# A change to a kernel

A Trainium2 kernel in Tile. Each change is traced through the code before it is run; then its result is given, and at the end why.

## The inputs

From the reference program:

~~~python
D_MODEL = 1024
BATCH = 1
SEQ = 256
DEPTH = 1
HEAD_DIM = 64
N_HEADS_A = D_MODEL // (2 * HEAD_DIM)
N_HEADS_B = D_MODEL // (2 * HEAD_DIM)
WIDTH_A = N_HEADS_A * HEAD_DIM
WIDTH_B = N_HEADS_B * HEAD_DIM
MIX_WIDTH = WIDTH_A + WIDTH_B
N_IDX_HEADS = 8
IDX_DIM = 64
TOPK_MAX = 256
D_FF = 2816
N_BUCKETS = 32
MAX_DISTANCE = 128
SPARSE_BLOCK = 32
SB_BLOCK = 128
N_SUBLAYERS = 3
N_MOD = 3 * N_SUBLAYERS
EPS = 1e-6
IN_SIZES = [WIDTH_A, WIDTH_A, WIDTH_A, N_IDX_HEADS * IDX_DIM, IDX_DIM, N_IDX_HEADS,
            WIDTH_B, WIDTH_B, WIDTH_B]
IN_COLS = sum(IN_SIZES)
IN_SPLITS = list(np.cumsum(IN_SIZES)[:-1])
DEPTH_2 = 2
N_A = DEPTH_2 // 2
N_B = DEPTH_2 - N_A
DIFF_HEADS = 8
DIFF_HEAD_DIM = 64
DIFF_V_DIM = 2 * DIFF_HEAD_DIM
DIFF_QK_WIDTH = DIFF_HEADS * 2 * DIFF_HEAD_DIM
DIFF_V_WIDTH = DIFF_HEADS * DIFF_V_DIM
MLA_HEADS = 8
MLA_NOPE = 128
MLA_ROPE = 64
MLA_V = 128
Q_LORA = 384
KV_LORA = 256
D_FF_2 = 4 * D_MODEL
ROPE_THETA = 10000.0
SUBLN_EPS = 1e-5
def setup_inputs(seed=0):
    out = dict(first_inputs(seed))
    for name, value in second_inputs(seed + 1).items():
        if name != "x":
            out[name + "_2"] = value
    return out
def setup_inputs(seed=0):
    import zlib
    import numpy as np
    out = dict(_drawn_inputs(seed))
    spreads = {}
    factors = {'g_out_b': 3.159,
     'attn_norm_g_2': 3.169,
     'lambda_q2_2': 8.0,
     'lambda_k2_2': 6.884,
     'subln_g_2': 4.569,
     'kv_in_norm_g_2': 8.0,
     'kv_norm_g_2': 8.0,
     'q_norm_g_2': 8.0,
     'mlp_norm_g_2': 2.743,
     'final_norm_g_2': 7.879,
     'lambda_q1_2': 6.194,
     'lambda_k1_2': 3.055}
    for name, (base, spread) in spreads.items():
        noise = np.random.default_rng([zlib.crc32(name.encode()), seed]).standard_normal(out[name].shape)
        drawn = base * np.exp(spread * noise) if base else spread * noise
        out[name] = __import__('jax').numpy.asarray(drawn.astype(out[name].dtype))
    for name, factor in factors.items():
        out[name] = (out[name] * factor).astype(out[name].dtype)
    return out
~~~

## The kernel

This version passes the check below. Parts that the changes do not touch are left out, as marked.

~~~python
import math
from contextlib import ExitStack
import numpy as np
import concourse.bass as bass
import concourse.tile as tile
from concourse import mybir
from concourse._compat import with_exitstack
F32 = mybir.dt.float32
F32R = mybir.dt.float32r
BF16 = mybir.dt.bfloat16
AF = mybir.ActivationFunctionType
ALU = mybir.AluOpType
PSUM = bass.MemoryType.PSUM
DRAM = bass.MemoryType.DRAM
P = 128
S = 256
D = 1024
KD = D // P
NFF = 2816 // P
NFF2 = 4096 // P
NEG = -1.0e30
TAKEN = -3.0e38
TOPK = 64
EPS = 1e-6
SUBLN_EPS = 1e-5
LAMBDA_INIT = 0.8 - 0.6 * math.exp(-0.0)
WI_SCALE = 512.0 ** -0.5
MLA_SCALE = 192.0 ** -0.5
BIASW = 384
NR = 7
NW = 10
AHEAD = NR - 2
RAWC = 1024
GRP = 4
M0 = 7
SPARE = (3, 0)
C_C = 0
C_GPRE = 8
C_GOUTA = 32
C_GOUTB = 36
C_ATT = 40
C_MLP = 56
C_KVIN = 72
C_KV = 80
C_QN = 82
C_SUB = 85
C_KIDX = 86
C_BADA = 87
NCOLS = 160
K_ID = 0
K_CM = 128
K_SM = 256
K_L = 384
K_ROPE = 512
NCONST = 768
def ffn_seq(M, start, grp):
    ops, d = [], 0
    for m in range(start, M):
        ops.append(("up", m))
        for _ in range(2 if m > start or not start else 0):
            if d < min(m, M - grp):
                ops.append(("dn", d))
                d += 1
    while d < M - grp:
        ops.append(("dn", d))
        d += 1
    return ops
def plan():
    out = []
    def ffn(f, start, ada):
        ada = list(ada)
        n = 0
        for op, m in ffn_seq(NFF, start, GRP) + [("dn", m) for m in range(NFF - GRP, NFF)]:
            keys = [("g", f, m), ("u", f, m)] if op == "up" else [("d", f, m)]
            for key in keys:
                out.append((key, 1024))
                n += 1
                if ada and n % 2 == 0:
                    out.append((ada.pop(0), 1024))
        assert not ada
    def mlp(l):
        for op, m in ffn_seq(NFF2, 0, GRP) + [("dn", m) for m in range(NFF2 - GRP, NFF2)]:
            out.append((("up" if op == "up" else "dn", l, m), 1024))
    def chunk(j):
        return [("ada", j, k) for k in range(8)]
    for k in range(9):
# ... lines 87 to 99 left out
    mix += [(("wout", k), 1024) for k in range(8)]
    ada = chunk(5) + chunk(6) + chunk(7)
    for i, p in enumerate(mix):
        out.append(p)
        if i >= 10 and ada:
            out.append((ada.pop(0), 1024))
    ffn(1, 0, chunk(8))
    for part in ("qk0", "v0", "qk1", "qk2", "v1", "qk3"):
        for q in range(4):
            out.append((("d" + part[:-1], int(part[-1]), q), 1024))
    for k in range(8):
        out.append((("woa", k), 1024))
    mlp(0)
    for q in range(4):
        out.append((("wdkv", q), 640))
    for q in range(4):
        out.append((("wdq", q), 768))
# ... lines 117 to 130 left out
def stream_offsets():
    off, res = 0, []
    for key, n in plan():
        res.append((key, n, off))
        off += P * n
    return res, off
def pack_stream(a):
# ... lines 138 to 142 left out
    o_qa, o_ka, o_va, o_qi, o_ki, _, o_qb, o_kb, o_vb = offs[:9]
    def ktiles(w):
        return w.reshape(w.shape[0] // P, P, w.shape[1]).transpose(1, 0, 2)
    def piece(key):
        n = key[0]
        if n == "ad0":
            _, k, q = key
            w = a["w_ada"][0][512 * q:512 * q + 512]
            w = np.concatenate([w[:, P * k:P * k + P], w[:, D + P * k:D + P * k + P]], axis=1)
        elif n == "s0":
            _, k, q = key
            w = a["w_ffn_up" if q else "w_ffn_gate"][0, 0][P * k:P * k + P, :M0 * P]
        elif n == "ada":
            _, j, k = key
            w = a["w_ada"][0][P * k:P * k + P, 1024 * j:1024 * j + 1024]
        elif n in ("g", "u"):
            w = a["w_ffn_gate" if n == "g" else "w_ffn_up"][0, key[1]][:, P * key[2]:P * key[2] + P]
        elif n == "d":
            w = a["w_ffn_down"][0, key[1]][P * key[2]:P * key[2] + P]
        elif n == "kiva":
            r = slice(P * key[1], P * key[1] + P)
            w = np.concatenate([w_in[r, o_ki:o_ki + 72], w_in[r, o_va:o_va + 512]], axis=1)
        elif n in ("qi", "qa", "ka", "qb", "kb"):
            o = {"qi": o_qi, "qa": o_qa, "ka": o_ka, "qb": o_qb, "kb": o_kb}[n] + P * key[1]
            w = w_in[:, o:o + P]
# ... lines 168 to 188 left out
        elif n in ("uqr", "uqn"):
# ... lines 190 to 196 left out
        elif n in ("ukvv", "ukn"):
# ... lines 198 to 208 left out
    for key, n, off in items:
        out[off:off + P * n].reshape(P, n)[:] = piece(key)
    return out
def pack_cols(a):
    def col(v):
        return v.reshape(-1, P).T
    out = np.zeros((P, NCOLS), np.float32)
    kidx = a["g_kidx"].reshape(64)
    for o, v in ((C_C, a["c"]), (C_GPRE, a["g_pre"]), (C_GOUTA, a["g_out_a"]), (C_GOUTB, a["g_out_b"]),
                 (C_ATT, a["attn_norm_g_2"]), (C_MLP, a["mlp_norm_g_2"]), (C_KVIN, a["kv_in_norm_g_2"]),
                 (C_KV, a["kv_norm_g_2"]), (C_QN, a["q_norm_g_2"]), (C_SUB, a["subln_g_2"]),
                 (C_KIDX, np.concatenate([kidx, kidx])), (C_BADA, a["b_ada"])):
        v = col(np.ascontiguousarray(v))
        out[:, o:o + v.shape[1]] = v
    return out
# ... lines 224 to 238 left out
def pack_onehot():
    u = np.arange(BIASW)
    n = np.maximum(255 - u, 0)
    nf = np.maximum(n, 1).astype(np.float32)
    large = 16 + (np.log(nf / np.float32(16)) / np.float32(math.log(8.0)) * np.float32(16)).astype(np.int32)
    b = np.where(n < 16, n, np.minimum(large, 31))
    return (np.arange(32)[:, None] == b[None, :]).astype(np.float32)
@with_exitstack
def model_kernel(ctx, tc, x, stream, cols, const, rows, bada, relb, onehot, out):
    nc = tc.nc
    act, dve, pool, pe = nc.scalar, nc.vector, nc.gpsimd, nc.tensor
    cp = ctx.enter_context(tc.tile_pool(name="cp", bufs=1))
    rawp = ctx.enter_context(tc.tile_pool(name="rawp", bufs=4))
    whp = ctx.enter_context(tc.tile_pool(name="whp", bufs=NR))
    wlp = ctx.enter_context(tc.tile_pool(name="wlp", bufs=NR))
    bigp = ctx.enter_context(tc.tile_pool(name="bigp", bufs=6))
    wk = ctx.enter_context(tc.tile_pool(name="wk", bufs=2))
    sm = ctx.enter_context(tc.tile_pool(name="sm", bufs=24))
    dp = ctx.enter_context(tc.tile_pool(name="dp", bufs=1, space=DRAM))
    accp = ctx.enter_context(tc.tile_pool(name="accp", bufs=4, space=PSUM))
    mmp = ctx.enter_context(tc.tile_pool(name="mmp", bufs=4, space=PSUM))
    ctx.enter_context(tc.manual_schedule())
    def big(dt, name):
        return bigp.tile([P, 8, S], dt, tag="big", name=name)
    def w1k(name):
        return wk.tile([P, D], F32, tag="w1k", name=name, bufs=5)
    def w512(name):
        return wk.tile([P, 512], F32, tag="w512", name=name, bufs=NW)
    def w256(name):
        return wk.tile([P, S], F32, tag="w256", name=name, bufs=8)
    def w128(name):
        return wk.tile([P, P], F32, tag="w128", name=name, bufs=4)
    def fhl():
        fh = wk.tile([P, S], F32R, tag="fh", name="fh", bufs=GRP + 1)
        fl = wk.tile([P, S], F32R, tag="fl", name="fl", bufs=GRP + 1)
        return fh, fl
    def junk(n):
        return wk.tile([P, 512], BF16, tag="junk", name="junk", bufs=1)[:, 0:n]
    def small(n=1):
        return sm.tile([P, 8], F32, tag="sm", name="sm")[:, 0:n]
    def abank():
        return accp.tile([P, 512], F32, tag="acc", name="acc")
    def bank():
        return mmp.tile([P, 512], F32, tag="mm", name="mm")
    def new_n():
        return big(F32R, "nh"), big(F32R, "nl")
    def new_acc():
        return [[abank() for _ in range(2)] for _ in range(2)]
    def tk(t):
        return slice(t * P, (t + 1) * P)
    cl = cp.tile([P, NCOLS], F32, name="cl")
    nc.sync.dma_start(cl, cols)
    h = [cp.tile([P, D], F32, name=f"h{t}") for t in range(2)]
    nc.sync.dma_start(h[0], x[tk(0), :])
    kc = cp.tile([P, NCONST], F32, name="kc")
    nc.scalar.dma_start(kc, const)
    nc.scalar.dma_start(h[1], x[tk(1), :])
    lamin = cp.tile([P, S], F32, name="lamin")
# ... lines 297 to 300 left out
    ones = cp.tile([P, P], F32, name="ones")
    pool.memset(ones, 1.0)
    nones = cp.tile([P, P], F32, name="nones")
    pool.memset(nones, -1.0)
    nhalf = cp.tile([P, 4], F32, name="nhalf")
    pool.memset(nhalf, -0.5)
    identb = cp.tile([P, P], BF16, name="identb")
    cmaskb = cp.tile([P, P], BF16, name="cmaskb")
    smaskb = cp.tile([P, P], BF16, name="smaskb")
    items, _ = stream_offsets()
    st = {"i": 0, "w": 0, "rel": 0, "lo": "dve"}
# ... lines 312 to 315 left out
    def load(key, n, off):
        raw = w1k("raw0") if key[0] == "ad0" else rawp.tile([P, RAWC], F32, tag="raw", name="raw")
        nc.sync.dma_start(raw[:, 0:n], stream[off:off + P * n].rearrange("(p w) -> p w", p=P))
        return raw[:, 0:n]
# ... lines 320 to 333 left out
        _, j, k = key
# ... lines 335 to 343 left out
    def pump_one():
        key, n, off = items[st["i"]]
        raw = load(key, n, off)
        st["i"] += 1
        if key[0] in ("ada", "ad0"):
# ... lines 349 to 354 left out
        else:
            wh = whp.tile([P, RAWC], F32R, tag="wh", name="wh")
            wl = wlp.tile([P, RAWC], F32R, tag="wl", name="wl")
# ... lines 358 to 366 left out
    def extra():
        return sum(i >= st["rel"] for i in spared)
    def pump(ahead=AHEAD):
        while st["i"] < len(items):
            if items[st["i"]][0][0] not in ("ada", "ad0") and st["w"] >= st["rel"] + ahead + extra():
                if not spare or ahead < NR:
                    break
            pump_one()
    def weights(*key):
        while key not in tiles:
            pump_one()
        return tiles[key]
    pending = []
    def tick(rate=2):
        for g in list(bg):
            if next(g, StopIteration) is StopIteration:
                bg.remove(g)
        while pending and rate and pending[0][0]():
            g = pending.pop(0)[1]
            next(g)
            bg.append(g)
            rate -= 1
        pump()
    def begin(g):
        if next(g, StopIteration) is not StopIteration:
            bg.append(g)
    def done(rate=2):
        st["rel"] += 1
        tick(rate)
    def mm(o, l, r, start=False):
        pe.matmul(o, l, r, start=start, stop=True, skip_group_check=True)
    def mode_a(o, w, c0, n, k, first):
        (wh, wl), (nh, nl) = w, n
        mm(o, wh[:, c0:c0 + P], nh[:, k, :], start=first)
        mm(o, wh[:, c0:c0 + P], nl[:, k, :])
        mm(o, wl[:, c0:c0 + P], nh[:, k, :])
    def mode_b(os, xh, xl, w, c0, N, first):
        wh, wl = w
        for j, o in enumerate(os):
            mm(o, xh, wh[:, c0 + j * N:c0 + j * N + N], start=first)
        for j, o in enumerate(os):
            mm(o, xh, wl[:, c0 + j * N:c0 + j * N + N])
        for j, o in enumerate(os):
            mm(o, xl, wh[:, c0 + j * N:c0 + j * N + N])
    def down(acc, x_, w, first):
        for t in range(2):
            mode_b(acc[t], x_[0][:, tk(t)], x_[1][:, tk(t)], w, 0, 512, first)
    class Tail:
        def __init__(self, acc, ws, xs, nspare=0):
            self.acc, self.ws, self.xs, self.first = acc, ws, xs, False
            spare.extend(big(F32R, "spare") for _ in range(nspare))
            pump(NR)
        def go(self, t, nn, part=None):
            for j in (range(len(self.ws)) if part is None else part):
                x_ = self.xs[j]
                wh, wl = self.ws[j]
                c = slice(512 * nn, 512 * nn + 512)
                o = self.acc[t][nn]
                mm(o, x_[0][:, tk(t)], wh[:, c], start=self.first and j == 0)
                mm(o, x_[0][:, tk(t)], wl[:, c])
                mm(o, x_[1][:, tk(t)], wh[:, c])
                if t == 1 and nn == 1:
                    st["rel"] += 1
    def rsqrt(o, v):
        pool.tensor_tensor(o, v, nhalf[:, 0:v.shape[-1]], op=ALU.pow)
    def square_sum(p_, n, acc_, scale=None):
        act.activation(junk(p_.shape[-1]), p_, AF.Square, scale=1.0 / math.sqrt(n) if scale is None else scale,
                       accum_out=acc_)
    def inv_rms(ss, eps=EPS):
        v = small()
        if ss.shape[-1] == 2:
            dve.tensor_scalar(v, ss[:, 0:1], ss[:, 1:2], eps, op0=ALU.add, op1=ALU.add)
        else:
            dve.tensor_scalar(v, ss, eps, None, op0=ALU.add)
        r = small()
        rsqrt(r, v)
        return r
    def rms_of(parts, n, eps=EPS):
        ss = small(len(parts))
        for i, p_ in enumerate(parts):
            square_sum(p_, n, ss[:, i:i + 1])
        return inv_rms(ss, eps)
    def half(t, i):
        return h[t][:, i * 512:(i + 1) * 512]
    def transposes(src, n):
        tp = bank()
        for j in range(n):
            pe.transpose(tp[:, j * P:(j + 1) * P], src[:, j * P:(j + 1) * P], ident)
        return tp
    def gsplit(dh, dl, tp, g):
        act.activation(dh, tp, AF.Copy, scale=g)
        dve.scalar_tensor_tensor(dl, tp, g, dh.bitcast(F32), op0=ALU.mult, op1=ALU.subtract)
    def gsplits(dh, dl, tp, gcol):
        nb = dh.shape[1]
        for j in range(nb):
            act.activation(dh[:, j, :], tp[:, j * P:(j + 1) * P], AF.Copy, scale=cl[:, gcol + j:gcol + j + 1])
        for j in range(nb):
            dve.scalar_tensor_tensor(dl[:, j, :], tp[:, j * P:(j + 1) * P], cl[:, gcol + j:gcol + j + 1],
                                     dh[:, j, :].bitcast(F32), op0=ALU.mult, op1=ALU.subtract)
    def mod(i, hf, tp, on_act):
        y2 = w512("y2").rearrange("p (a b) -> p a b", a=4)
        for j in range(4):
            k = 4 * hf + j
            a, b = ac_a[:, i, k:k + 1], ac_b[:, i, k:k + 1]
            if on_act:
                act.activation(y2[:, j, :], tp[:, j * P:(j + 1) * P], AF.Identity, scale=a, bias=b)
            else:
                dve.tensor_scalar(y2[:, j, :], tp[:, j * P:(j + 1) * P], a, b, op0=ALU.mult, op1=ALU.add)
        return y2
    def evac_gain(n, t, hf, tp, gcol):
        gsplits(n[0][:, 4 * hf:4 * hf + 4, tk(t)], n[1][:, 4 * hf:4 * hf + 4, tk(t)], tp, gcol + 4 * hf)
    class Post:
        def __init__(self, acc, G, t):
            self.acc, self.G, self.t = acc[t], G, t
            self.ss, self.u = small(2), [None, None]
        def sq(self, nn):
            square_sum(self.acc[nn], D, self.ss[:, nn:nn + 1])
        def u_(self, nn):
            self.u[nn] = w512("u")
            dve.tensor_tensor(self.u[nn], self.acc[nn], self.G[:, nn * 512:(nn + 1) * 512], op=ALU.mult)
        def a(self, nn):
            self.sq(nn)
            self.u_(nn)
        def b(self):
            self.r = inv_rms(self.ss)
        def c(self, nn):
            hs = half(self.t, nn)
            dve.scalar_tensor_tensor(hs, self.u[nn], self.r, hs, op0=ALU.mult, op1=ALU.add)
    class Pre1:
        def __init__(self, i, n, t):
            self.i, self.n, self.t, self.ss = i, n, t, small(2)
            self.y, self.tp = [None, None], [None, None]
        def stat(self, hf):
            square_sum(half(self.t, hf), D, self.ss[:, hf:hf + 1])
        def r_(self):
            self.r = inv_rms(self.ss)
        def yy(self, hf):
            self.y[hf] = w512("y")
            if hf:
                act.activation(self.y[hf], half(self.t, hf), AF.Copy, scale=self.r)
            else:
                dve.tensor_scalar(self.y[hf], half(self.t, hf), self.r, None, op0=ALU.mult)
        def T(self, hf):
            self.tp[hf] = transposes(self.y[hf], 4)
        def M(self):
            self.y2 = [mod(self.i, hf, self.tp[hf], hf == 1) for hf in range(2)]
        def E(self, hf, eng):
            dh, dl = (x_[:, 4 * hf:4 * hf + 4, tk(self.t)] for x_ in self.n)
            act.activation(dh, self.y2[hf], AF.Copy)
            eng.tensor_tensor(dl, self.y2[hf], dh.bitcast(F32), op=ALU.subtract)
    def enter_block1(tail, acc, G, i, n, mid):
        p0, p1 = Post(acc, G, 0), Post(acc, G, 1)
        q0, q1 = Pre1(i, n, 0), Pre1(i, n, 1)
        tail.go(0, 0)
        p0.a(0)
        tail.go(0, 1)
        p0.sq(1)
        p0.b()
        p0.u_(1)
        p0.c(0)
        q0.stat(0)
        p0.c(1)
        q0.stat(1)
        q0.r_()
        tail.go(1, 0)
        q0.yy(0)
        q0.yy(1)
        p1.a(0)
        tail.go(1, 1)
        q0.T(0)
        q0.T(1)
        p1.sq(1)
        p1.b()
        q0.M()
        q0.E(0, pool)
        q0.E(1, dve)
        p1.u_(1)
        p1.c(0)
        q1.stat(0)
        p1.c(1)
        q1.stat(1)
        q1.r_()
        mid()
        q1.yy(0)
        q1.yy(1)
        q1.T(0)
        q1.T(1)
        q1.M()
        q1.E(0, pool)
        q1.E(1, dve)
    def enter_block2(tail, add, pres, first, whole=False):
        def T(t, hf):
            return transposes(half(t, hf), 4)
        def E(t, hf, tp):
            for n, g in pres:
                evac_gain(n, t, hf, tp, g)
        tail.go(0, 0)
        add(0, 0)
        tail.go(0, 1)
        if whole:
            add(0, 1)
            tail.go(1, 0)
            add(1, 0)
            tps = [T(0, 0), T(0, 1)]
            E(0, 0, tps[0])
            E(0, 1, tps[1])
            tail.go(1, 1)
            add(1, 1)
            for f in first:
                f()
            for hf in range(2):
                E(1, hf, T(1, hf))
            return
        tp = T(0, 0)
        E(0, 0, tp)
        add(0, 1)
        tail.go(1, 0)
        tp = T(0, 1)
        E(0, 1, tp)
        add(1, 0)
        n = len(tail.ws)
        tail.go(1, 1, range(n // 2))
        tp = T(1, 0)
        tail.go(1, 1, range(n // 2, n))
        E(1, 0, tp)
        add(1, 1)
        first[0]()
        tp = T(1, 1)
        E(1, 1, tp)
        for f in first[1:]:
            f()
    sc = cp.tile([P, 8], F32, name="sc")
    act.activation(sc, cl[:, C_C:C_C + 8], AF.Silu)
    ac_a = cp.tile([P, 3, 8], F32, name="ac_a")
    ac_b = cp.tile([P, 3, 8], F32, name="ac_b")
    bp1 = cp.tile([P, 72], F32, name="bp1")
    G = {}
    def ada_columns(j, a):
        for _ in range(4 if j == 3 else 2):
            yield
        ps = bank()
        for k in range(8):
            mm(ps[:, 2 * k:2 * k + 1], a[:, k * P:(k + 1) * P], ones[:, 0:1], start=(k == 0))
# ... lines 610 to 617 left out
    def ada_gate(j, a):
# ... lines 619 to 625 left out
        for _ in range(4):
            yield
        g = wk.tile([P, D], F32, tag="G", name="G", bufs=1)
# ... lines 629 to 633 left out
        G[i] = g
    for j in (3, 4, 6, 7):
        ada_end[j] = ada_columns
    for j in (2, 5, 8):
        ada_end[j] = ada_gate
    def swiglu(ps, fh, fl):
        sg = w256("sg")
        act.activation(sg, ps[:, 0:S], AF.Silu)
        dve.tensor_tensor(sg, sg, ps[:, S:2 * S], op=ALU.mult)
        def split():
            act.activation(fh, sg, AF.Copy)
            dve.tensor_tensor(fl, sg, fh.bitcast(F32), op=ALU.subtract)
        return split
    def ffn_steps(f, n, start, F, acc, ps0=None):
        for op, m in ffn_seq(NFF, start, GRP):
            if op == "up":
                ps = ps0 if m == start and ps0 is not None else bank()
                for c, name in ((0, "g"), (S, "u")):
                    w = weights(name, f, m)
                    for k in range(8):
                        mode_a(ps[:, c:c + S], w, k * P, n, k, k == 0 and c == 0)
                    if c:
                        F[m] = fhl()
                        sp = swiglu(ps, *F[m])
                        done()
                        sp()
                    else:
                        done()
            else:
                down(acc, F[m], weights("d", f, m), m == 0)
                done()
        last = range(NFF - GRP, NFF)
        return Tail(acc, [weights("d", f, m) for m in last], [F[m] for m in last], SPARE[f])
    def start_ffn():
# ... lines 668 to 680 left out
        acc = [abank() for _ in range(4)] + [bank() for _ in range(M0 - 4)]
        red = [None]
        def reduce_():
            ps = red[0] = bank()
            for i in range(2):
                a = ada_acc["a"][i]
                mm(ps[:, 0:1], a[:, 0:P], ones[:, 0:1], start=(i == 0))
                mm(ps[:, 2:3], a[:, P:2 * P], ones[:, 0:1])
        def modulated(k):
            ps = red[0]
            dve.tensor_tensor(ac_b[:, 0, k:k + 1], ps[:, 0:1], cl[:, C_BADA + k:C_BADA + k + 1], op=ALU.add)
            dve.scalar_tensor_tensor(ac_a[:, 0, k:k + 1], ps[:, 2:3], bp1[:, 8 + k:9 + k], cl[:, C_GPRE + k:C_GPRE + k + 1],
                                     op0=ALU.add, op1=ALU.mult)
            y2 = w256("y2")
            act.activation(y2, yT[:, k, :], AF.Identity, scale=ac_a[:, 0, k:k + 1], bias=ac_b[:, 0, k:k + 1])
            act.activation(n[0][:, k, :], y2, AF.Copy)
            dve.tensor_tensor(n[1][:, k, :], y2, n[0][:, k, :].bitcast(F32), op=ALU.subtract)
        def first(k, q):
            w = weights("s0", k, q)
            for m in range(M0):
                mode_a(acc[m][:, q * S:q * S + S], w, m * P, n, k, k == 0 and q == 0)
            st["rel"] += 1
        def pump_s(lo):
            st["lo"] = lo
            pump_one()
# ... lines 706 to 725 left out
        F = {m: (Fh[:, m, :], Fl[:, m, :]) for m in range(M0)}
        ps = bank()
# ... lines 728 to 732 left out
    def mlp(l, tail, add, next_rr):
        n = new_n()
        F = {}
        first_ps = [bank() for _ in range(0)]
        def up(m, ps, ks, w):
            for k in ks:
                mode_a(ps[:, 0:S], w, k * P, n, k, k == 0)
        def relu2(m, ps):
            F[m] = fhl()
            rl, ff = w256("rl"), w256("ff")
            act.activation(rl, ps[:, 0:S], AF.Relu)
            dve.tensor_tensor(ff, rl, rl, op=ALU.mult)
            def split():
                act.activation(F[m][0], ff, AF.Copy)
                dve.tensor_tensor(F[m][1], ff, F[m][0].bitcast(F32), op=ALU.subtract)
            return split
        pb = {}
        def chunk(m, ks):
            if m not in pb:
                pb[m] = bank()
            up(m, pb[m], ks, weights("up", l, m))
        enter_block2(tail, add, [(n, C_MLP + 8 * l)],
                     [lambda: chunk(0, (0, 1)), lambda: (chunk(0, (2, 3)), chunk(1, (0, 1, 2, 3)))])
        for m in range(2):
            chunk(m, (4, 5, 6, 7))
            sp = relu2(m, pb[m])
            done()
            sp()
        rr = []
        for t in range(2):
            r = rms_of([half(t, 0), half(t, 1)], D)
            r2 = cp.tile([P, 1], F32, name=f"r2_{l}_{t}")
            dve.tensor_tensor(r2, r, r, op=ALU.mult)
            rr.append(r2)
        acc = new_acc()
        for op, m in ffn_seq(NFF2, 0, GRP):
            if op == "up":
                if m < 2:
                    continue
                ps = bank()
                up(m, ps, range(8), weights("up", l, m))
                sp = relu2(m, ps)
                done()
                sp()
            else:
                down(acc, F[m], weights("dn", l, m), m == 0)
                done()
        last = range(NFF2 - GRP, NFF2)
        tail = Tail(acc, [weights("dn", l, m) for m in last], [F[m] for m in last])
        def add_out(t, nn):
            hs = half(t, nn)
            dve.scalar_tensor_tensor(hs, acc[t][nn], rr[t], hs, op0=ALU.mult, op1=ALU.add)
        return tail, add_out
    rb = cp.tile([32, 8], F32, name="rb")
# ... lines 787 to 789 left out
    def position_bias(biasT):
        for _ in range(12):
            yield
        ps = bank()
# ... lines 794 to 796 left out
        scr = dp.tile([8, P, BIASW], F32, name="scr")
        nc.gpsimd.dma_start(scr, v.unsqueeze(1).broadcast_to([8, P, BIASW]))
        for _ in range(6):
            yield
        flat = scr.rearrange("h p u -> h (p u)")[:, 127:127 + P * (BIASW - 1)]
        nc.gpsimd.dma_start(biasT, flat.rearrange("h (p u) -> p h u", u=BIASW - 1)[:, :, 0:S])
    def proj_b(ps, name, n, q, N, per, ts, rel=True):
        w = weights(*name, q)
        for t in ts:
            for kk in range(per):
                k = per * q + kk
                mode_b([ps[t][:, 0:N]], n[0][:, k, tk(t)], n[1][:, k, tk(t)], w, N * kk, N, k == 0)
    BLK = ((1, 0, S), (0, S, P))
    def mixers(tail, acc0, biasT):
        n = new_n()
        nh, nl = n
        A, B = [None, None], [None, None]
        def kiva(k, t):
            w = weights("kiva", k)
            if A[t] is None:
                A[t], B[t] = abank(), abank()
            mode_b([A[t][:, 0:292], B[t][:, 0:292]], nh[:, k, tk(t)], nl[:, k, tk(t)], w, 0, 292, k == 0)
        G5 = 7
        def mid():
            st["lo"] = "pool"
            for k in range(G5):
                kiva(k, 0)
        enter_block1(tail, acc0, G[0], 1, n, mid)
        act.preload_act_table_set("natural_log_exp_and_others")
        st["lo"] = "alt"
        for k in range(G5):
            kiva(k, 1)
            done()
        for k in range(G5, 8):
            kiva(k, 0)
            kiva(k, 1)
            done()
        va = w1k("va").rearrange("p (a b) -> p a b", a=2)
        flags = {}
        kiT = cp.tile([P, S], F32, name="kiT")
        wis = [cp.tile([P, 8], F32, name=f"wi{t}") for t in range(2)]
# ... lines 838 to 860 left out
        selb = [cp.tile([P, S], BF16, name=f"selb{t}") for t in range(2)]
# ... lines 862 to 879 left out
        def topk():
            st["lo"] = "pool"
            for i in range(TOPK // 8):
                m8 = [small(8) for _ in range(2)]
                for t in (1, 0):
                    W = P * (t + 1)
                    dve.max(m8[t], z[t][:, 0:W])
                for t in (1, 0):
                    W = P * (t + 1)
# ... lines 889 to 892 left out
            for t in (1, 0):
                W = P * (t + 1)
# ... lines 895 to 1003 left out
        def qk_proj(a, b, m):
            ps = abank()
            qk = w512("qk").rearrange("p (a b) -> p a b", a=2)
            for j, name in enumerate((a, b)):
                w = weights(name, m)
                for k in range(8):
                    mode_a(ps[:, j * S:(j + 1) * S], w, k * P, n, k, k == 0 and j == 0)
                if j:
                    act.activation(qk[:, 0, :], ps[:, 0:S], AF.Copy, scale=0.125)
                    act.activation(qk[:, 1, :], ps[:, S:2 * S], AF.Copy)
                    flags[a, m] = qk
                done(1)
# ... lines 1016 to 1024 left out
        ps = [abank() for _ in range(2)]
# ... lines 1026 to 1031 left out
        acc = new_acc()
# ... lines 1033 to 1054 left out
        ws = [weights("wout", 4 + k) for k in range(4)]
        st["lo"] = "dve"
        return Tail(acc, ws, [(db[:, k, :], db[:, 4 + k, :]) for k in range(4)]), acc
    def rope_tabs(t, r, name):
        cs = cp.tile([P, 2, 64], F32, name=name)
        dve.tensor_scalar(cs.rearrange("p a b -> p (a b)"), kc[:, K_ROPE + P * t:K_ROPE + P * t + P], r, None,
                          op0=ALU.mult)
        return cs
    def rope(o, ps, nh_, cs):
        t1 = w512("t1")[:, 0:64 * nh_].rearrange("p (a b) -> p a b", b=64)
        t2 = w512("t2")[:, 0:64 * nh_].rearrange("p (a b) -> p a b", b=64)
        src = ps.rearrange("p (a b) -> p a b", b=64)
        dve.tensor_tensor(t1, src, cs[:, 0:1, :].broadcast_to([P, nh_, 64]), op=ALU.mult)
        for a, b in ((0, 32), (32, 0)):
            dve.tensor_tensor(t2[:, :, a:a + 32], src[:, :, b:b + 32], cs[:, 1:2, a:a + 32].broadcast_to([P, nh_, 32]),
                              op=ALU.mult)
        pool.tensor_tensor(o.rearrange("p (a b) -> p a b", b=64), t1, t2, op=ALU.add)
    def softmax_rows(s, ps, rsum):
        nm = small()
        dve.tensor_reduce(nm, ps, axis=mybir.AxisListType.X, op=ALU.max, negate=True)
        act.activation(s, ps, AF.Exp, bias=nm, accum_out=rsum)
    nlam = cp.tile([P, 1], F32, name="nlam")
    def lambdas():
        jk = w128("ljk")[:, 0:64]
        d, e = small(2), small(2)
        for i in range(2):
            dve.tensor_tensor_reduce(out=jk, in0=lamin[:, 128 * i:128 * i + 64], in1=lamin[:, 128 * i + 64:128 * i + 128],
                                     scale=1.0, scalar=0.0, op0=ALU.mult, op1=ALU.add, accum_out=d[:, i:i + 1])
        act.activation(e, d, AF.Exp)
        dve.scalar_tensor_tensor(nlam, e[:, 1:2], -LAMBDA_INIT, e[:, 0:1], op0=ALU.add, op1=ALU.subtract)
    def diff_attention(tail, add):
        n = new_n()
        ps0 = [None, None]
        def t0_pieces(qs):
            if ps0[0] is None:
                ps0[0] = abank()
            for q in qs:
                proj_b(ps0, ("dqk", 0), n, q, 512, 2, (0,))
        enter_block2(tail, add, [(n, C_ATT)], [lambda: t0_pieces((0,)), lambda: t0_pieces((1, 2, 3))],
                     whole=True)
        ps0[1] = abank()
        st["lo"] = "alt"
        rr, tabs = [], []
        for t in range(2):
            rr.append(rms_of([half(t, 0), half(t, 1)], D))
            tabs.append(rope_tabs(t, rr[t], f"ropa{t}"))
        rk = [cp.tile([P, 1], F32, name=f"rd{t}") for t in range(2)]
# ... lines 1102 to 1108 left out
        def qk_finish(j, ps):
            QK = w1k("QK").rearrange("p (a b) -> p a b", a=4)
# ... lines 1111 to 1182 left out
        for part in ("v0", "qk1", "qk2", "v1", "qk3"):
# ... lines 1184 to 1196 left out
    def head_lazy(f, hd):
        g = f(hd)
        yield from g
    def attention_out(name, oT, flags):
        acc = new_acc()
# ... lines 1202 to 1206 left out
        while ("o", 7) not in flags:
            tick(1)
        st["lo"] = "dve"
        tail = Tail(acc, [weights(name, k) for k in range(4, 8)], [(oT[0][:, k, :], oT[1][:, k, :]) for k in range(4, 8)])
        def add(t, nn):
            hs = half(t, nn)
            dve.tensor_tensor(hs, acc[t][nn], hs, op=ALU.add)
        return tail, add
    def latent_attention(tail, add):
        n2, n1 = new_n(), new_n()
        kps = [None, None]
        def t0_pieces(qs):
            if kps[0] is None:
                kps[0] = abank()
            for q in qs:
                proj_b(kps, ("wdkv",), n2, q, 320, 2, (0,))
        enter_block2(tail, add, [(n2, C_KVIN), (n1, C_ATT + 8)],
                     [lambda: t0_pieces((0,)), lambda: t0_pieces((1, 2, 3))])
        kps[1] = abank()
        st["lo"] = "alt"
        rr, tabs = [], []
        for t in range(2):
            rr.append(cp.tile([P, 1], F32, name=f"rm{t}"))
            dve.tensor_copy(rr[t], rms_of([half(t, 0), half(t, 1)], D))
            tabs.append(rope_tabs(t, rr[t], f"ropb{t}"))
        flags = {}
        krT = cp.tile([P, S], F32, name="krT")
        def lora(ps, nb, gcol, name, extra=None):
            d = big(F32R, name)
            cs = []
            if extra:
                extra[0]()
            for t in range(2):
                c = w512("c")[:, 0:nb * P]
                act.activation(c, ps[t][:, 0:nb * P], AF.Copy, scale=rr[t])
                cs.append(c)
            rs = [rms_of([cs[t]], nb * P) for t in range(2)]
            for t in range(2):
                dve.tensor_scalar(cs[t], cs[t], rs[t], None, op0=ALU.mult)
            yield
            if extra:
                extra[1]()
            for t in range(2):
                tp = transposes(cs[t], nb)
                gsplits(d[:, 0:nb, tk(t)], d[:, 4:4 + nb, tk(t)], tp, gcol)
            flags[name] = (d[:, 0:nb, :], d[:, 4:4 + nb, :])
        krs = []
        def kr_a():
            for t in range(2):
                kr = w128("kr")
                rope(kr[:, 0:64], kps[t][:, 256:320], 1, tabs[t])
                pool.tensor_copy(kr[:, 64:128], kr[:, 0:64])
                krs.append(kr)
        def kr_b():
            tp = bank()
            for t in range(2):
                pe.transpose(tp[:, tk(t)], krs[t], ident)
            act.activation(krT, tp[:, 0:S], AF.Copy)
        for q in range(4):
            proj_b(kps, ("wdkv",), n2, q, 320, 2, (1,))
            if q == 3:
                bg.append(lora(kps, 2, C_KV, "ckv", (kr_a, kr_b)))
            done()
        qps = [abank() for _ in range(2)]
        for q in range(4):
            proj_b(qps, ("wdq",), n1, q, 384, 2, (0, 1))
            if q == 3:
                bg.append(lora(qps, 3, C_QN, "cq"))
            done()
        while "ckv" not in flags:
            tick()
# ... lines 1278 to 1288 left out
        def k_nope(q):
            w = weights("ukn", q)
            for i in range(2):
                ps = abank()
                for j in range(2):
                    for k in range(2):
                        mode_a(ps[:, j * S:(j + 1) * S], w, (2 * (2 * i + j) + k) * P, ckv, k, k == 0 and j == 0)
                hd = 4 * q + 2 * i
                act.activation(knT[:, hd:hd + 2, :], ps.rearrange("p (a b) -> p a b", a=2), AF.Copy)
            flags["kn", q] = True
            done(1)
# ... lines 1300 to 1305 left out
        ps = [abank() for _ in range(2)]
        tq = [kc[:, K_ROPE + P * t:K_ROPE + P * t + P].rearrange("p (a b) -> p a b", a=2) for t in range(2)]
        def q_rope():
            ros = []
            for t in range(2):
                ro = w512("ro")
                rope(ro, ps[t], 8, tq[t])
                ros.append(ro)
            yield
            for t in range(2):
                tp = transposes(ros[t], 4)
                act.activation(qrT[:, :, tk(t)], tp.rearrange("p (a b) -> p a b", a=4), AF.Copy, scale=MLA_SCALE)
            flags["qr"] = True
# ... lines 1319 to 1366 left out
        def q_nope(q):
            w = weights("uqn", q)
            p_ = abank()
            for j in range(2):
                for k in range(3):
                    mode_a(p_[:, j * S:(j + 1) * S], w, (3 * j + k) * P, cq, k, k == 0 and j == 0)
            act.activation(qnT[:, 2 * q:2 * q + 2, :], p_.rearrange("p (a b) -> p a b", a=2), AF.Copy, scale=MLA_SCALE)
            flags["qn", q] = True
            done(2)
# ... lines 1376 to 1381 left out
    n, F, ps = start_ffn()
    biasT = big(F32, "biasT")
    bg.append(position_bias(biasT))
    acc = new_acc()
    tail = ffn_steps(0, n, M0, F, acc, ps)
    tail, acc1 = mixers(tail, acc, biasT)
    n = new_n()
    act.preload_act_table(AF.Silu)
    enter_block1(tail, acc1, G[1], 2, n, lambda: None)
    acc = new_acc()
    tail = ffn_steps(1, n, 0, {}, acc)
    p = [Post(acc, G[2], t) for t in range(2)]
    def add_post(t, nn):
        p[t].a(nn)
        if nn == 1:
            p[t].b()
            p[t].c(0)
            p[t].c(1)
    tail, add = diff_attention(tail, add_post)
    tail, add = mlp(0, tail, add, None)
    tail, add = latent_attention(tail, add)
    tail, add = mlp(1, tail, add, None)
# ... lines 1404 to 1407 left out
        for nn in range(2):
# ... lines 1409 to 1412 left out
        for nn in range(2):
# ... lines 1414 to 1417 left out
def kernel(**inputs):
# ... lines 1419 to 1435 left out
    args = [nc.dram_tensor(k, v.shape, mybir.dt.from_np(v.dtype), kind="ExternalInput").ap() for k, v in arrays.items()]
    args.append(nc.dram_tensor("out_0_dram", (S, D), F32, kind="ExternalOutput").ap())
# ... lines 1438 to 1442 left out
~~~

## The check

Each version is built for the chip and then run in the instruction-level simulator with its race detector on. The run must end, and the outputs must be finite and agree with the reference within bounds. A version can fail by a data race, a semaphore race, a deadlock, NaN or inf, wrong values, a read of memory that it has not written, or a refusal by the build. The simulator fills memory that was never written with NaN and refuses most reads of bytes that still belong to an earlier tile. Tile gives a tile its slot at its first write; tiles of one tag take their slots in the order in which the code first writes them, while other ready work may be reordered; a deadlock over slots is found when the kernel is built.

## Change 1, to the kernel above

~~~diff
--- before.py
+++ after.py
@@ -31,7 +31,8 @@
 NW = 10
 AHEAD = NR - 2
 RAWC = 1024
-GRP = 4
+GRP = 6
+NF = 5
 M0 = 7
 SPARE = (3, 0)
 C_C = 0
@@ -268,10 +269,15 @@
         return wk.tile([P, S], F32, tag="w256", name=name, bufs=8)
     def w128(name):
         return wk.tile([P, P], F32, tag="w128", name=name, bufs=4)
-    def fhl():
-        fh = wk.tile([P, S], F32R, tag="fh", name="fh", bufs=GRP + 1)
-        fl = wk.tile([P, S], F32R, tag="fl", name="fl", bufs=GRP + 1)
-        return fh, fl
+    def f_tiles(F, m, M):
+        if M - GRP <= m < M - GRP + 2:
+            if m == M - GRP:
+                F["x"] = wk.tile([P, D], F32R, tag="w1k", name="fx", bufs=5)
+            c = 512 * (m - M + GRP)
+            F[m] = F["x"][:, c:c + S], F["x"][:, c + S:c + 2 * S]
+        else:
+            F[m] = (wk.tile([P, S], F32R, tag="fh", name="fh", bufs=NF),
+                    wk.tile([P, S], F32R, tag="fl", name="fl", bufs=NF))
     def junk(n):
         return wk.tile([P, 512], BF16, tag="junk", name="junk", bufs=1)[:, 0:n]
     def small(n=1):
@@ -413,20 +419,24 @@
             mode_b(acc[t], x_[0][:, tk(t)], x_[1][:, tk(t)], w, 0, 512, first)
     class Tail:
         def __init__(self, acc, ws, xs, nspare=0):
-            self.acc, self.ws, self.xs, self.first = acc, ws, xs, False
+            self.acc, self.ws, self.xs = acc, ws, xs
             spare.extend(big(F32R, "spare") for _ in range(nspare))
             pump(NR)
-        def go(self, t, nn, part=None):
-            for j in (range(len(self.ws)) if part is None else part):
-                x_ = self.xs[j]
-                wh, wl = self.ws[j]
-                c = slice(512 * nn, 512 * nn + 512)
-                o = self.acc[t][nn]
-                mm(o, x_[0][:, tk(t)], wh[:, c], start=self.first and j == 0)
-                mm(o, x_[0][:, tk(t)], wl[:, c])
-                mm(o, x_[1][:, tk(t)], wh[:, c])
-                if t == 1 and nn == 1:
-                    st["rel"] += 1
+        def one(self, j, t, nn):
+            x_, (wh, wl) = self.xs[j], self.ws[j]
+            c = slice(512 * nn, 512 * nn + 512)
+            o = self.acc[t][nn]
+            mm(o, x_[0][:, tk(t)], wh[:, c])
+            mm(o, x_[0][:, tk(t)], wl[:, c])
+            mm(o, x_[1][:, tk(t)], wh[:, c])
+        def go(self, t, nn):
+            for j in range(len(self.ws)):
+                self.one(j, t, nn)
+        def t1(self, a=0, b=None):
+            for j in range(a, len(self.ws) if b is None else b):
+                for nn in range(2):
+                    self.one(j, 1, nn)
+                st["rel"] += 1
     def rsqrt(o, v):
         pool.tensor_tensor(o, v, nhalf[:, 0:v.shape[-1]], op=ALU.pow)
     def square_sum(p_, n, acc_, scale=None):
@@ -528,30 +538,33 @@
         p0.c(1)
         q0.stat(1)
         q0.r_()
-        tail.go(1, 0)
+        n = len(tail.ws) - 2
+        tail.t1(0, n)
         q0.yy(0)
         q0.yy(1)
-        p1.a(0)
-        tail.go(1, 1)
         q0.T(0)
         q0.T(1)
-        p1.sq(1)
-        p1.b()
+        tail.t1(n)
         q0.M()
         q0.E(0, pool)
         q0.E(1, dve)
+        p1.sq(0)
+        p1.sq(1)
+        p1.b()
+        p1.u_(0)
         p1.u_(1)
         p1.c(0)
         q1.stat(0)
         p1.c(1)
         q1.stat(1)
         q1.r_()
-        mid()
+        mid[0]()
         q1.yy(0)
         q1.yy(1)
         q1.T(0)
         q1.T(1)
         q1.M()
+        mid[1]()
         q1.E(0, pool)
         q1.E(1, dve)
     def enter_block2(tail, add, pres, first, whole=False):
@@ -565,12 +578,13 @@
         tail.go(0, 1)
         if whole:
             add(0, 1)
-            tail.go(1, 0)
-            add(1, 0)
+            n = len(tail.ws) - 2
+            tail.t1(0, n)
             tps = [T(0, 0), T(0, 1)]
+            tail.t1(n)
             E(0, 0, tps[0])
             E(0, 1, tps[1])
-            tail.go(1, 1)
+            add(1, 0)
             add(1, 1)
             for f in first:
                 f()
@@ -580,17 +594,16 @@
         tp = T(0, 0)
         E(0, 0, tp)
         add(0, 1)
-        tail.go(1, 0)
+        n = len(tail.ws) // 2
+        tail.t1(0, n)
         tp = T(0, 1)
+        tail.t1(n)
         E(0, 1, tp)
         add(1, 0)
-        n = len(tail.ws)
-        tail.go(1, 1, range(n // 2))
-        tp = T(1, 0)
-        tail.go(1, 1, range(n // 2, n))
-        E(1, 0, tp)
         add(1, 1)
         first[0]()
+        tp = T(1, 0)
+        E(1, 0, tp)
         tp = T(1, 1)
         E(1, 1, tp)
         for f in first[1:]:
@@ -653,7 +666,7 @@
                     for k in range(8):
                         mode_a(ps[:, c:c + S], w, k * P, n, k, k == 0 and c == 0)
                     if c:
-                        F[m] = fhl()
+                        f_tiles(F, m, NFF)
                         sp = swiglu(ps, *F[m])
                         done()
                         sp()
@@ -738,7 +751,7 @@
             for k in ks:
                 mode_a(ps[:, 0:S], w, k * P, n, k, k == 0)
         def relu2(m, ps):
-            F[m] = fhl()
+            f_tiles(F, m, NFF2)
             rl, ff = w256("rl"), w256("ff")
             act.activation(rl, ps[:, 0:S], AF.Relu)
             dve.tensor_tensor(ff, rl, rl, op=ALU.mult)
@@ -817,11 +830,11 @@
                 A[t], B[t] = abank(), abank()
             mode_b([A[t][:, 0:292], B[t][:, 0:292]], nh[:, k, tk(t)], nl[:, k, tk(t)], w, 0, 292, k == 0)
         G5 = 7
-        def mid():
+        def mid(a, b):
             st["lo"] = "pool"
-            for k in range(G5):
+            for k in range(a, b):
                 kiva(k, 0)
-        enter_block1(tail, acc0, G[0], 1, n, mid)
+        enter_block1(tail, acc0, G[0], 1, n, (lambda: mid(0, 4), lambda: mid(4, G5)))
         act.preload_act_table_set("natural_log_exp_and_others")
         st["lo"] = "alt"
         for k in range(G5):
@@ -1387,7 +1400,7 @@
     tail, acc1 = mixers(tail, acc, biasT)
     n = new_n()
     act.preload_act_table(AF.Silu)
-    enter_block1(tail, acc1, G[1], 2, n, lambda: None)
+    enter_block1(tail, acc1, G[1], 2, n, (lambda: None, lambda: None))
     acc = new_acc()
     tail = ffn_steps(1, n, 0, {}, acc)
     p = [Post(acc, G[2], t) for t in range(2)]
~~~

### Trace

1. The diff, in order.
 - Constants: `GRP` 4→6, which reshapes `plan()` and `ffn_seq`; `NF = 5` is new.
 - `fhl` becomes `f_tiles`: tags `fh`/`fl` with `NF` slots, and the first two of the last six go to one `w1k` tile.
 - `Tail`: `go(t, nn)` loses `part`; `one` and `t1(a, b)` are added; `st["rel"]` now moves in `t1`.
 - `enter_block1`: token tile 1 goes through `t1`, the `p1` calls move, and `mid` becomes a pair.
 - `enter_block2`: both branches use `t1`; in the non-whole branch `T(1, 0)` and `E(1, 0)` move behind `first[0]()`.
 - `ffn_steps` and `relu2` call `f_tiles`.
 - `mixers`: `mid(a, b)`; the two `enter_block1` calls pass pairs.

2. `GRP = 6` and the order of pieces. `plan()` and the loops share `ffn_seq(M, start, GRP)`, so the stream follows. For FFN 0, M=22, start=7, M-grp=16: up 7 alone; up 8, dn 0,1; up 9, dn 2,3; up 10, dn 4,5; up 11, dn 6,7; up 12, dn 8,9; up 14, dn 12,13; up 15, dn 14; up 16, dn 15; then ups 17 to 21. The tail is 16 to 21, matching `range(NFF - GRP, NFF)`. The order agrees.

3. Do five `fh` slots suffice? In FFN 0, m<7 live in `Fh`. At up 11 the live ones are 7,8,9,10,11, five. Dn 6,7 frees 7, so up 12 has 8 to 12, again five. Dn 8,9 leaves 10 to 12, and up 13 makes four. At the end 18 to 21 hold four. With start=0 two are live in the middle. The MLP with M=32 puts 26,27 in `w1k` and holds 28 to 31. `NF = 5` equals the old `GRP + 1`, so the footprint is unchanged.

4. `F["x"]` is `[P, D]` F32R, 4096 bytes per partition, the size of the other `w1k` tiles. For m=M-6, c=0: columns 0:256 and 256:512; for m=M-5, c=512: 512:768 and 768:1024. No overlap. `split` writes each half with ACT and DVE before `one` reads it. The string key meets no integer lookup. Whether unseen `w1k` users (among them `ada_item`, partly left out) crowd the five slots cannot be seen; the printed `va` and `QK` come after block entry, when the tail has read its tile.

5. Six tail weights in `NR = 7` slots: `weights` forces the sixth, one above `AHEAD = 5`, still within seven. `t1` raises `rel` once per j: n=4 then 2 in `enter_block1`, 3 and 3 in the plain `enter_block2`, six in all. `mid` takes kiva 0 to 6 after those six are released, and FFN 0 also has three spares. No printed cycle over slots.

6. `Tail.one` drops `start=self.first and j == 0`; `first` was always False, so nothing changes. `down` with m == 0 opens each bank. `t1` alternates `acc[1][0]` and `acc[1][1]`, two separate banks, and the transposes between them go to `mmp` banks. The Trainium skill's PSUM page confines the clearing of accumulate bits to the bank and quadrants written, so the partial sums survive.

7. `enter_block1`: `q0.T` reads `y` made from `half(0, ...)` after `p0.c`; `p1.sq`, `b`, `u_`, `c` all follow `t1(n)`. `mid[0]` reads `nh[:, k, tk(0)]` for k 0 to 3 and `mid[1]` for 4 to 6, both after `q0.E(0, ...)` and `q0.E(1, ...)`, which fill all eight k of token tile 0. `kiva(k, 0)` never touches token tile 1. `A[0]` and `B[0]` follow the last reads of `acc[0]`. That reorder closes.

8. `enter_block2` with `whole=True` (only `diff_attention`): `add(0, 1)` finishes `h[0]` before `T(0, 0)`; `E(0, ...)` precedes `first`, and `t0_pieces` calls `proj_b(..., (0,))`, which reads `tk(0)` only. Adds (1,0) and (1,1) precede `T(1, hf)`. Closed.

9. The non-whole branch now runs: go(0,0), add(0,0), go(0,1), T(0,0), E(0,0), add(0,1), t1(0,3), T(0,1), t1(3), E(0,1), add(1,0), add(1,1), `first[0]()`, T(1,0), E(1,0), T(1,1), E(1,1), the rest of `first`. Question: does `first[0]` read anything that `E(1, 0)` was to write?
 - `latent_attention`: `t0_pieces((0,))` reads `n2` at `tk(0)` with k=0,1. `E(0, 0)` wrote k 0 to 3 there. Closed.
 - `mlp`: `lambda: chunk(0, (0, 1))` calls `up(0, ps, (0, 1), ...)`, then `mode_a(ps[:, 0:S], w, k * P, n, k, k == 0)`. That function's moving operand is `nh[:, k, :]`, all 256 columns, both token tiles.

10. Who writes `nh[:, 0:2, 128:256]`? `evac_gain(n, t, hf, ...)` writes `n[0][:, 4 * hf:4 * hf + 4, tk(t)]`. For k=0,1 the right half comes only from t=1, hf=0, that is `E(1, 0)`. Before the change `E(1, 0)` stood ahead of `first[0]()`; now it stands behind. `n = new_n()` is made fresh at the top of `mlp`, its slot first written by `E(0, 0)` on columns 0:128, and no printed line fills columns 128:256 earlier. The first `mm` in `mode_a` with k=0 therefore reads 128 columns per partition that are unwritten in this tile and, in a reused `big` slot, last held an older tile's data. `nl` is in the same state.

11. Could Tile's ordering rescue it? Dependencies follow code order: a read ahead of the write gets a write-after-read edge, so `E(1, 0)` is held behind the matmul and not the reverse. The second lambda's chunks with k 2,3 come after `E(1, 1)` and are sound; the products of k 0,1 for m=0 are never redone. Some lines of `mlp` are marked as left out, but the `chunk`, `up` and `enter_block2` lines that decide this are printed.

12. Weighing. The slot counts, weight releases, PSUM groups and `w1k` halves close on the printed lines. The fault in steps 9 to 11 is certain on every schedule: `mlp(0, ...)` reads token tile 1 of `n` before anyone writes it. A slot deadlock at build over unseen `w1k` users is only possible. The simulator is expected to refuse the read, or meet its NaN fill, at the first `up` matmul of MLP 0; wrong values would only be the consequence.

Verdict before the run: it reads memory that it has not written, or goes out of bounds (chance of passing: 3 in 100).

### Result

The version read memory that it had not written, or went out of bounds.

~~~text
RuntimeError: Attempt to read data for sbuf tensor nh_7677 (id: 1340) accessed memory that's potentially conflicting with
  - nh_4238 (line 263, id: 699)
~~~

## Trying a fix

Steps 9 and 10 found this. The tile read, `nh_7677`, is likely the `nh` of `mlp`; `nh_4238`, to whose entry line 263 belongs, is likely the older `big` tile in that slot. `E(1, 0)` must precede `first[0]()`; `first[0]()` can still precede `T(1, 1)`.

~~~diff
--- before.py
+++ after.py
@@ -602,7 +602,7 @@
         add(1, 0)
         add(1, 1)
-        first[0]()
         tp = T(1, 0)
         E(1, 0, tp)
+        first[0]()
         tp = T(1, 1)
         E(1, 1, tp)
~~~

`E(1, 0)` fills k 0 to 3 of token tile 1 before `chunk(0, (0, 1))` reads k 0 and 1; `E(0, 0)` filled the other half. The transposes and `pb` banks are taken in the order used before change 1, so four `mm` slots should suffice. `add(1, 0)` still precedes `T(1, 0)`. The remaining risk is a fault hidden by the first, perhaps an unseen `w1k` user or a left-out caller of `Tail`; the build already passed, which makes a slot deadlock unlikely. Chance of passing: 88 in 100.

The patched version passed the check.

The pass bears out that `E(1, 0)` has to stand ahead of `first[0]()` as long as the first lambda of `mlp` reads k 0 and 1 of both token tiles; the patched version was not run on a chip. The patch cures the fault: both token halves of k 0 and 1 are written before `chunk(0, (0, 1))` reads them. It gives up the place of `first[0]()` ahead of `T(1, 0)`, which `latent_attention` could keep. Moving `chunk(0, (0, 1))` into the second lambda of `mlp` is another place to mend, which was not run.

## Why change 1 failed

Rule, from the code and the checker's statement: both token halves must be written before a full-width read, because a half that the new tile has not written holds none of its values: a reused `big` slot still holds the older tile's bytes, and memory never written holds NaN in the simulator. The earlier passing kernel had the same lambda in `mlp`, but `E(1, 0, tp)` preceded `first[0]()`.

A chip would be harmed too (not run): the code multiplies stale data and never redoes those products.

The trace in hindsight. Steps 9 to 11 decided it.

Step 5 is false in part: "n=4 then 2 in `enter_block1`, 3 and 3 in the plain `enter_block2`, six in all". That holds only for six-weight tails. The `mixers` tail has four weights, giving 2 and 2 in the second `enter_block1`; the `attention_out` tails, `range(4, 8)`, also give 2 and 2 on entry to `mlp`. Step 9 repeats the error with "t1(0,3)" and "t1(3)": on entry to `mlp` they are `t1(0, 2)` and `t1(2)`.

Two slips do not touch the verdict. Step 2's list goes from up 12 to up 14 and omits up 13 with dn 10 and 11. Step 11's "Some lines of `mlp` are marked as left out" is false: `mlp` is printed in full.

Step 4 left unseen `w1k` users open, and step 12 a slot deadlock at build. The patched version passed with the `w1k` tile and `NF = 5` unchanged, so neither was a fault there.

To carry over. When a change moves producer calls past a callback, check for every caller which slice the callback reads: here one caller, `latent_attention`, read one token half, while `mlp` read both.
